# Macaron block with attention and mLSTM, then modulated sparse-attention layers

A Trainium2 kernel in raw Bass, and a series of changes to it. Each change is traced through the code, then its result is given.

`program` is traced twice, once to collect the list of weight chunks and once to fill one instruction queue per engine through `Queues.put`. Each queued instruction may raise its semaphore and return a token (semaphore, count), and a later instruction names such tokens in `w` to wait on them. Weights arrive by DMA in four `RAW` slots, are split into high and low parts in three `WH`/`WL` slots, and feed PE matmuls into eight PSUM banks. Small rings over `TS`, `ADA` and other SBUF tiles keep the token that frees each slot, while generators in `background` are advanced by `pump` so that their work is interleaved with the projections. Many SBUF tensors share addresses, and tokens or the order of tracing keep their lifetimes apart.

## The inputs

The reference program's inputs, by name, type and shape:

~~~text
x: float32 [1, 512, 1024]
ffn1_pre_g: float32 [1, 1024]
ffn1_w_gate: float32 [1, 1024, 2816]
ffn1_w_up: float32 [1, 1024, 2816]
ffn1_w_down: float32 [1, 2816, 1024]
ffn1_post_g: float32 [1, 1024]
mix_pre_g: float32 [1, 1024]
w_in: float32 [1, 1024, 10760]
conv_w: float32 [1, 4, 2048]
conv_b: float32 [1, 2048]
mlstm_i_bias: float32 [1, 4]
mlstm_f_bias: float32 [1, 4]
mlstm_head_g: float32 [1, 1024]
w_att_branch: float32 [1, 512, 1024]
w_mlstm_branch: float32 [1, 1024, 1024]
w_out: float32 [1, 1024, 1024]
mix_post_g: float32 [1, 1024]
ffn2_pre_g: float32 [1, 1024]
ffn2_w_gate: float32 [1, 1024, 2816]
ffn2_w_up: float32 [1, 1024, 2816]
ffn2_w_down: float32 [1, 2816, 1024]
ffn2_post_g: float32 [1, 1024]
c_2: float32 [1, 1024]
positions_2: int32 [1, 512]
ada_w_2: float32 [2, 1024, 6144]
ada_b_2: float32 [2, 6144]
norm1_g_2: float32 [2, 1024]
norm2_g_2: float32 [2, 1024]
attn_w_in_2: float32 [1, 1024, 2120]
attn_q_norm_g_2: float32 [1, 64]
attn_k_norm_g_2: float32 [1, 64]
idx_k_ln_g_2: float32 [1, 64]
idx_k_ln_b_2: float32 [1, 64]
attn_w_out_2: float32 [1, 1024, 1024]
conv_w_in_2: float32 [1, 1024, 3072]
conv_w_2: float32 [1, 3, 1024]
conv_w_out_2: float32 [1, 1024, 1024]
ffn_w_gate_2: float32 [2, 1024, 2816]
ffn_w_up_2: float32 [2, 1024, 2816]
ffn_w_down_2: float32 [2, 2816, 1024]
~~~

## The kernel

This version passes the check below. Parts that the changes do not touch are left out, as marked.

~~~python
from contextlib import ExitStack
import numpy as np
import concourse.bass as bass
from concourse import mybir
F32 = mybir.dt.float32
F32R = mybir.dt.float32r
I32 = mybir.dt.int32
ALU = mybir.AluOpType
ACT = mybir.ActivationFunctionType
AX = mybir.AxisListType
P = 128
T = 512
D = 1024
DK = D // P
FF = 2816
FK = FF // P
EPS = 1e-6
NEG = -3.0e38
MASKED = -1.0e30
NRAW = 4
NSPL = 3
INV_2PI = 0.15915494309189535
PI_A = 6.28125
PI_B = 1.9350051879882812e-03
PI_C = 3.0199157663446332e-07
PI = 3.141592653589793
ROUND = 12582912.0
SIN_MAX = 3.1415925
C_ID, C_ONE, C_EPS, C_INVF, C_LOW, C_TRI, C_B64, C_R1, C_R2, C_SEL = (
    0, 128, 256, 257, 260, 388, 516, 644, 676, 804)
C_N = 1316
# ... lines 32 to 61 left out
    def __init__(self, aps):
        self.aps, self.free, self.n = list(aps), [None] * len(aps), 0
    def take(self):
        i = self.n % len(self.aps)
        self.n += 1
        return i, self.aps[i], self.free[i]
class Queues:
    def __init__(self, sems):
        self.sems = sems
        self.ops = {e: [] for e in ("pe", "act", "dve", "pool", "sp")}
        self.count = {s: 0 for s in sems}
        self.seen = {e: {} for e in self.ops}
    def put(self, eng, fn, a, k, w, sem, step):
        q, seen = self.ops[eng], self.seen[eng]
        for t in w:
            if t is not None and seen.get(t[0], 0) < t[1]:
                seen[t[0]] = t[1]
                q.append(("wait", self.sems[t[0]], t[1]))
        if sem is None:
            q.append(("op", fn, a, k, None, 0))
            return None
        self.count[sem] += step
        q.append(("op", fn, a, k, self.sems[sem], step))
        return (sem, self.count[sem])
    def now(self):
        return [(s, self.count[s]) for s in ("pe", "act", "dve", "pool")]
    def run(self, eng, e):
        for op in self.ops[eng]:
            if op[0] == "wait":
                e.wait_ge(op[1], op[2])
            else:
                ins = op[1](*op[2], **op[3])
                if op[4] is not None:
                    ins.then_inc(op[4], op[5])
class Split:
    def __init__(self, hi, lo):
        self.hi, self.lo, self.tok, self.hi_tok = hi, lo, {}, {}
def program(nc, q, mem, A, out, cst, cs_tab, fm_tab, plan):
    chunks = []
    V, S, G, PE, SP = nc.vector, nc.scalar, nc.gpsimd, nc.tensor, nc.sync
    def dve(fn, *a, w=(), **k):
        return q.put("dve", fn, a, k, w, "dve", 1)
    def act(fn, *a, w=(), **k):
        return q.put("act", fn, a, k, w, "act", 1)
    def pool(fn, *a, w=(), **k):
        return q.put("pool", fn, a, k, w, "pool", 1)
    def mm(o, l, r, start, stop, w=(), done=False):
        return q.put("pe", PE.matmul, (o, l, r), dict(start=start, stop=stop), w, "pe" if done else None, 1)
    def tr(o, i, ident, w=(), done=False):
        return q.put("pe", PE.transpose, (o, i, ident), {}, w, "pe" if done else None, 1)
    def load(o, i, sem, w=(), eng="sp"):
        fn = SP.dma_start if eng == "sp" else G.dma_start
        return q.put(eng, fn, (o, i), {}, w, sem, 16)
    C = mem["C"]
# ... lines 116 to 118 left out
    TS = mem["TS"]
    PS = mem["PS"]
    VT, MOD, SM = mem["VT"], mem["MOD"], mem["SM"]
    bfree = [None] * 8
    def bank(b):
        return PS[:, b, :]
    st = dict(use=0, dma=0, spl=0, hold=False, pool=False)
    raw_tok, spl_tok, pe_done = {}, {}, {}
    RAW, WH, WL = mem["RAW"], mem["WH"], mem["WL"]
    def issue_dma(j):
        pieces, nk = plan[j]
        r = j % NRAW
        for c0, ap in pieces:
            n = ap.shape[1]
            tok = load(RAW[:, r, 0:nk, c0:c0 + n], ap.rearrange("(k p) n -> p k n", p=P), f"raw{r}",
                       w=[spl_tok.get(j - NRAW)])
        raw_tok[j] = tok
    def issue_split(j):
        pieces, nk = plan[j]
        r, s = j % NRAW, j % NSPL
        wd = max(c0 + ap.shape[1] for c0, ap in pieces)
        prev = pe_done.get(j - NSPL)
        t = act(S.activation, WH[:, s, 0:nk, 0:wd], RAW[:, r, 0:nk, 0:wd], ACT.Copy, w=[raw_tok[j], prev])
        e, fn = (pool, G.tensor_tensor) if st["pool"] else (dve, V.tensor_tensor)
        spl_tok[j] = e(fn, WL[:, s, 0:nk, 0:wd], RAW[:, r, 0:nk, 0:wd],
                         WH[:, s, 0:nk, 0:wd].bitcast(F32), ALU.subtract, w=[t, raw_tok[j], prev])
    def advance(i):
        while True:
            j = st["dma"]
            if j < len(plan) and j <= i + NRAW and (j < NRAW or j - NRAW in spl_tok):
                issue_dma(j)
                st["dma"] += 1
                continue
            j = st["spl"]
            if not st["hold"] and j < st["dma"] and j < i + NSPL and (j < NSPL or j - NSPL in pe_done):
                issue_split(j)
                st["spl"] += 1
                continue
            break
    def use(pieces, nk):
        i = st["use"]
        st["use"] += 1
        chunks.append((pieces, nk))
        if plan is None:
            return i, WH[:, 0], WL[:, 0], None
        advance(i)
        s = i % NSPL
        return i, WH[:, s], WL[:, s], spl_tok[i]
    def wslice(w, r0, nk, c0, n):
        return [(0, w[r0:r0 + nk * P, c0:c0 + n])]
    background = []
    def pump():
        for g in list(background):
            try:
                next(g)
            except StopIteration:
                background.remove(g)
    def drain():
        while background:
            pump()
    busy = [False] * 8
    def grab(pool_):
        while True:
            for b in pool_:
                if not busy[b]:
                    busy[b] = True
                    pool_.remove(b)
                    pool_.append(b)
                    return b
            yield
    def release(b, t):
        bfree[b] = t
        busy[b] = False
    def fm(pieces, nk, x, kt0, b, first=True, last=True, n=P):
        i, wh, wl, wt = use(pieces, nk)
        o = PS[0:n, b, :]
# ... lines 195 to 206 left out
        return t
    def fm_head(chs, x, each=None, after=None):
        used = [use(pieces, DK) for pieces, _ in chs]
        for k in range(DK):
# ... lines 211 to 241 left out
    XR, VS = mem["XR"], mem["VS"]
    def rows(ap):
        if len(ap.shape) == 2:
            return ap.rearrange("a (r c) -> (a r) c", c=P)
        return ap.rearrange("a j (r c) -> (a j r) c", c=P)
# ... lines 247 to 254 left out
    col, n_all, sizes, t_vs = {}, 0, [], [None] * 4
    def load_stage(g, eng):
        nonlocal n_all
        r = 0
# ... lines 259 to 274 left out
    IB, FB = mem["IB"], mem["FB"]
    load(IB[:, :], A["mlstm_i_bias"].rearrange("a h -> h a"), "ib", eng="pool")
    t_ib = load(FB[:, :], A["mlstm_f_bias"].rearrange("a h -> h a"), "ib", eng="pool")
    t_c2 = load(C[:, C_LOW:C_N], cst[:, C_LOW:C_N], "c2", eng="pool")
    def vec(name, k=0):
        c = col[name] + k
        return VT[:, c:c + 1]
# ... lines 282 to 285 left out
    CA, ADA, ASUM = mem["CA"], mem["ADA"], mem["ASUM"]
    ada = dict(n=0, sum=None, read=None, ca=None, mod=None)
    ada_in, ada_done = {}, {}
    def ada_load(m):
        if m < 192:
            c, k = (m // 8) % 12, m % 8
            ada_in[m] = load(ADA[:, m % 2, :], A["ada_w_2"][m // 96][k * P:(k + 1) * P, c * 512:(c + 1) * 512],
                             f"ada{m % 2}", w=[ada_done.get(m - 2)])
    def ada_step():
# ... lines 295 to 307 left out
        if m < 192:
            k = m % 8
            w = [ada_in[m], ada["ca"], ada["read"], ada["sum"]]
            if k == 0:
                t = pool(G.tensor_scalar, ASUM[:, :], ADA[:, m % 2, :], CA[:, 0:1], None, ALU.mult, w=w)
            else:
                src = ADA[:, m % 2, :]
                t = pool(G.tensor_scalar, src, src, CA[:, k:k + 1], None, ALU.mult, w=w)
                t = pool(G.tensor_tensor, ASUM[:, :], ASUM[:, :], src, ALU.add, w=[t])
            ada["sum"] = ada_done[m] = t
            ada_load(m + 2)
        ada["n"] += 1
    for m in range(2):
        ada_load(m)
    sq = Ring([TS[:, 4, :], TS[:, 5, :]])
    nt = Ring([TS[:, i, :] for i in range(4)])
    acc, diag, RC = TS[:, 6, :], TS[:, 7, :], mem["RC"]
    ss = dict(tok=None, n=0, free=None, pre=None, rc=None)
    x_tok = [None] * DK
    RB, CB = 4, 5
    def sqrt_table():
        ss["pre"] = act(S.activation, RC[:, 4:5], eps, ACT.Sqrt, w=[t_c, ss["pre"]])
    def sumsq(src, w, eng="dve"):
        if ss["n"] == 0:
            t0 = act(S.activation, acc, src, ACT.Square, w=list(w) + [ss["free"]])
            ss["tok"] = t0
            sqrt_table()
        else:
            i, ap, fr = sq.take()
            t0 = act(S.activation, ap, src, ACT.Square, w=list(w) + [fr])
            if ss["n"] == DK - 1:
                ss["last"] = i, ap, t0
            else:
                e, fn = (pool, G.tensor_tensor) if eng == "pool" else (dve, V.tensor_tensor)
                ss["tok"] = sq.free[i] = e(fn, acc, acc, ap, ALU.add, w=[t0, ss["tok"]])
        ss["n"] += 1
        return t0
    def column_sums(src, first, last, w):
        for tb in range(4):
            t = q.put("pe", PE.matmul, (PS[:, CB, tb:tb + 1], src[:, tb * P:(tb + 1) * P], ones[:, 0:1]),
                      dict(start=first and tb == 0, stop=last, skip_group_check=True),
                      list(w) + ([bfree[CB]] if first else []), "pe" if tb == 3 else None, 1)
        return t
    def rstd_rows():
        i, ap, t = ss["last"]
        column_sums(acc, True, False, [ss["tok"], t_c])
        t = column_sums(ap, False, True, [t])
        ss["free"], ss["n"] = t, 0
        sq.free[i] = t
        t = act(S.activation, RC[:, 0:4], PS[:, CB, 0:4], ACT.Sqrt, bias=eps, scale=1.0 / D, w=[t, ss["rc"]])
        bfree[CB] = t
        t = dve(V.reciprocal, RC[:, 0:4], RC[:, 0:4], w=[t])
        w = [t] + q.now()
        for tb in range(4):
            t = dve(V.tensor_scalar, diag[:, tb * P:(tb + 1) * P], ident, RC[:, tb:tb + 1], None, ALU.mult, w=w)
        ss["rc"] = t
        if plan is not None and st["use"] < len(plan):
            advance(st["use"])
        return t
    def rstd_bank(t):
        return mm(bank(RB), ones, diag, True, True, w=[t, bfree[RB]], done=True)
    def finish_rstd():
        return rstd_bank(rstd_rows())
    H = Split(HH, HL)
    def normed(t_r, gain, shift=None, t_g=None):
        def each(k):
            i, ap, fr = nt.take()
            t = dve(V.scalar_tensor_tensor, ap, X[:, k, :], gain(k), bank(RB), ALU.mult, ALU.mult, w=[t_r, t_g, x_tok[k], fr])
            bfree[RB] = t
            if shift is None:
                t2 = act(S.activation, HH[:, k, :], ap, ACT.Copy, w=[t])
            else:
                t2 = act(S.activation, HH[:, k, :], ap, ACT.Identity, bias=shift(k), w=[t])
            H.hi_tok[k] = t2
            hi = HH[:, k, :].bitcast(F32)
            if k % 2:
                if shift is not None:
                    t2 = act(S.activation, ap, ap, ACT.Identity, bias=shift(k), w=[t2])
                t3 = pool(G.tensor_tensor, HL[:, k, :], ap, hi, ALU.subtract, w=[t2, t])
            elif shift is None:
                t3 = dve(V.tensor_tensor, HL[:, k, :], ap, hi, ALU.subtract, w=[t2, t])
            else:
                t3 = dve(V.scalar_tensor_tensor, HL[:, k, :], ap, shift(k), hi, ALU.add, ALU.subtract, w=[t2, t])
            nt.free[i] = t3
            H.tok[k] = t3
        return each
    def scaled(k, src, w, gain):
        t = H.hi_tok[k] = act(S.activation, HH[:, k, :], src, ACT.Copy, scale=gain(k), w=w)
        t = H.tok[k] = dve(V.scalar_tensor_tensor, HL[:, k, :], src, gain(k), HH[:, k, :].bitcast(F32),
                           ALU.mult, ALU.subtract, w=[t] + list(w))
        return t
    def split_to(x, k, src, w, cols=slice(0, T)):
        hi, lo = x.hi[:, k, cols], x.lo[:, k, cols]
        t = act(S.activation, hi, src, ACT.Copy, w=w)
        t = dve(V.tensor_tensor, lo, src, hi.bitcast(F32), ALU.subtract, w=[t] + list(w))
        x.tok[k] = t
        return t
    HG = mem["HG"]
    def turn_vectors(g):
        c0, n = sizes[g]
        t = tr(PS[:, 7, c0:c0 + n], VS[0:n, g, :], C[0:n, C_ID:C_ID + n], w=[t_vs[g], t_c, bfree[7]], done=True)
        bfree[7] = dve(V.tensor_copy, VT[:, c0:c0 + n], PS[:, 7, c0:c0 + n], w=[t])
        return bfree[7]
    def turn_x(k):
        b = 1 + k % 4
        for tb in range(4):
            t = tr(PS[:, b, tb * P:(tb + 1) * P], XR[:, tb, k * P:(k + 1) * P], ident,
                   w=[t_x, t_c, bfree[b]], done=tb == 3)
        x_tok[k] = t
    t_v = turn_vectors(0)
    ada["ca"] = act(S.activation, CA[:, :], VT[:, col["c_2"]:col["c_2"] + 8], ACT.Silu, w=[t_v])
    for k in range(4):
        turn_x(k)
    if plan is not None:
        issue_split(0)
        st["spl"] = 1
    def first_tile(k):
        if k == 4 and plan is not None:
            st["hold"] = False
            advance(0)
        b = 1 + k % 4
        t = scaled(k, bank(b), [x_tok[k], t_v], lambda j: vec("ffn1_pre_g", j))
        t = x_tok[k] = dve(V.tensor_copy, X[:, k, :], bank(b), w=[x_tok[k]])
        bfree[b] = t
    def first_sums(k):
        sumsq(X[:, k, :], [x_tok[k]], "pool")
        if k < 4:
            turn_x(k + 4)
    U = Split(mem["UH"], mem["UL"])
    silu_r = Ring([TS[:, 0, :], TS[:, 1, :]])
    prod_r = Ring([TS[:, 2, :], TS[:, 3, :]])
    RS = TS[:, 8, :]
    def ffn_up(wg, wu, each, after=None, heads=2, scale=False, between=None):
        t = {}
        before = q.now()
        order = [(n, w) for n in range(FK) for w in range(2)]
        def chunk(n, w):
            return wslice((wg, wu)[w], 0, DK, n * P, P), (2 * n) % 4 + w
        for key, tok in zip(order, fm_head([chunk(*o) for o in order[:heads]], H, each, after)):
            t[key] = tok
        if scale:
            tr_ = rstd_rows()
            for n, w in order[heads:4]:
                c, b = chunk(n, w)
                t[n, w] = fm(c, DK, H, 0, b)
            tr_ = rstd_bank(tr_)
            t_rs = bfree[RB] = act(S.activation, RS, bank(RB), ACT.Copy, w=[tr_] + before)
        for i in range(2):
            silu_r.free[i], prod_r.free[i] = nt.free[i], nt.free[2 + i]
        for n in range(FK):
            for w in range(2):
                if (n, w) not in t:
                    c, b = chunk(n, w)
                    t[n, w] = fm(c, DK, H, 0, b)
            bg, bu = (2 * n) % 4, (2 * n) % 4 + 1
            i, s_ap, fr = silu_r.take()
            if scale:
                ts_ = bfree[bg] = dve(V.tensor_tensor, s_ap, bank(bg), RS, ALU.mult, w=[t[n, 0], fr, t_rs] + before)
                ts_ = act(S.activation, s_ap, s_ap, ACT.Silu, w=[ts_])
            else:
                ts_ = bfree[bg] = act(S.activation, s_ap, bank(bg), ACT.Silu, w=[t[n, 0], fr] + before)
            j, p_ap, fr = prod_r.take()
            if scale:
                tp = bfree[bu] = dve(V.tensor_tensor, p_ap, RS, bank(bu), ALU.mult, w=[t[n, 1], fr, t_rs])
                tp = dve(V.tensor_tensor, p_ap, p_ap, s_ap, ALU.mult, w=[ts_, tp])
            else:
                tp = bfree[bu] = dve(V.tensor_tensor, p_ap, s_ap, bank(bu), ALU.mult, w=[ts_, t[n, 1], fr])
            silu_r.free[i] = tp
            prod_r.free[j] = split_to(U, n, p_ap, [tp])
            if between and n == 3:
                between()
        for i in range(2):
            nt.free[i], nt.free[2 + i] = silu_r.free[i], prod_r.free[i]
    def ffn_down(wd, n, b):
        for c, nk in ((0, 8), (8, 8), (16, 6)):
            t = fm(wslice(wd, c * P, nk, n * P, P), nk, U, c, b, first=c == 0, last=c == 16)
        return t
    def keep_f(n, b, t, gain):
        t0 = act(S.activation, F16[:, n, :], bank(b), ACT.Copy, scale=gain(n), w=[t] + gk["hg"])
        bfree[b] = sumsq(bank(b), [t, t0])
    def residual_tile(t_r, k, on_pool):
        i, ap, fr = nt.take()
        t = dve(V.tensor_tensor, ap, F16[:, k, :], bank(RB), ALU.mult, w=[t_r, fr])
        bfree[RB] = t
        e, fn = (pool, G.tensor_tensor) if on_pool else (dve, V.tensor_tensor)
        nt.free[i] = x_tok[k] = e(fn, X[:, k, :], X[:, k, :], ap, ALU.add, w=[t])
    def ffn_first(each, after, heads, wg, wu, wd, post, between=None):
        ffn_up(wg, wu, each, after, heads, True, between)
        for n in range(DK):
            keep_f(n, n % 4, ffn_down(wd, n, n % 4), lambda k: HG[:, post + k:post + k + 1])
    def later_vectors():
        for g in range(1, 4):
            t = turn_vectors(g)
        gk["hg"] = []
        for j, name in enumerate(("ffn1_post_g", "ffn2_post_g")):
            gk["hg"].append(dve(V.tensor_scalar, HG[:, 8 * j:8 * j + 8], VT[:, col[name]:col[name] + 8], 0.5, None,
                                ALU.mult, w=[t]))
    gk = {}
    ffn_first(first_tile, first_sums, 1, A["ffn1_w_gate"][0], A["ffn1_w_up"][0], A["ffn1_w_down"][0], 0, later_vectors)
    t_r = finish_rstd()
    for k in range(DK):
        residual_tile(t_r, k, k % 3 > 0)
        sumsq(X[:, k, :], [x_tok[k]])
    t_r = finish_rstd()
    CS1, FMT = mem["CS1"], mem["FMT"]
    before = q.now()
    t_cs = load(CS1[0:32, :], cs_tab, "cs", w=before, eng="pool")
    t_fm = load(FMT[:, :], fm_tab, "fm", w=before, eng="pool")
    w_in = A["w_in"][0]
    SETS = mem["SETS"]
    set_free = [[], []]
    AT, ML, MG = Split(mem["ATH"], mem["ATL"]), Split(mem["MLH"], mem["MLL"]), Split(mem["MGH"], mem["MGL"])
    lb = Ring([0, 1])
    def lbank():
        return lb.take()[1]
    XB = [5, 6]
    def gates():
        ig, xf, nz, lf, cb = (TS[0:4, i, :] for i in range(5))
        t_ig = dve(V.tensor_scalar, ig, PS[0:4, gk["bi"], :], IB[:, 0:1], None, ALU.add, w=[gk["ti"], t_ib] + before)
        bfree[gk["bi"]] = t_ig
        t = dve(V.tensor_scalar, xf, PS[0:4, gk["bf"], :], FB[:, 0:1], None, ALU.add, w=[gk["tf"], t_ib])
        bfree[gk["bf"]] = t
        t1 = act(S.activation, nz, xf, ACT.Abs, w=[t])
        t1 = act(S.activation, nz, nz, ACT.Exp, scale=-1.0, w=[t1])
        t1 = act(S.activation, nz, nz, ACT.Ln, bias=C[0:4, C_ONE:C_ONE + 1], w=[t1])
        t = dve(V.scalar_tensor_tensor, lf, xf, 0.0, nz, ALU.min, ALU.subtract, w=[t1, t])
        t = dve(V.memset, xf, 1.0, w=[t])
        t = dve(V.tensor_tensor_scan, cb, xf, lf, 0.0, ALU.mult, ALU.add, w=[t])
        t_av = dve(V.tensor_tensor, ig, ig, cb, ALU.subtract, w=[t, t_ig])
        gk["mx"] = dve(V.tensor_tensor_scan, MX, ig, ig, 0.0, ALU.max, ALU.max, w=[t_av])
        t = dve(V.tensor_tensor, EM, cb, MX, ALU.add, w=[gk["mx"]])
        gk["em"] = act(S.activation, EM, EM, ACT.Exp, scale=-1.0, w=[t])
        for _ in range(8):
            yield
        b = yield from grab(XB)
        for sb in range(4):
            t = tr(PS[:, b, sb * 4:sb * 4 + 4], ig[:, sb * P:(sb + 1) * P], C[0:4, C_ID:C_ID + 4],
                   w=[t_av, bfree[b]], done=sb == 3)
# ... lines 546 to 548 left out
    MX, EM = TS[0:4, 7, :], TS[0:4, 8, :]
    AVT = mem["AVT"]
    gk["bi"], gk["bf"] = 7, 2
    gk["ti"], gk["tf"] = fm_head(
        [(wslice(w_in, 0, DK, 8704, P), gk["bi"]), (wslice(w_in, 0, DK, 8708, P), gk["bf"])],
        H, normed(t_r, lambda k: vec("mix_pre_g", k)))
    for e in ("pe", "act", "dve", "pool"):
        q.ops[e].append(("wait", q.sems["c2"], t_c2[1]))
    background.append(gates())
    pump()
    nt.free[0:4] = [None] * 4
    rope_t = Ring([TS[:, 5, :], TS[:, 6, :]])
    def rope_first(dst, t, tok, key):
        x = yield from grab(XB)
        t2 = mm(PS[0:32, x, :], C[0:32, C_R1:C_R1 + 32], dst[0:32, :], True, True, w=[t, bfree[x]], done=True)
        i, ap, fr = rope_t.take()
        t3 = dve(V.tensor_tensor, ap[0:32, :], PS[0:32, x, :], CS1[0:32, T:2 * T], ALU.mult, w=[t2, fr, t_cs] + before)
        release(x, t3)
        t4 = dve(V.tensor_tensor, dst[0:32, :], dst[0:32, :], CS1[0:32, 0:T], ALU.mult, w=[t, t2])
        t4 = dve(V.tensor_tensor, dst[0:32, :], dst[0:32, :], ap[0:32, :], ALU.add, w=[t4, t3])
        rope_t.free[i] = t4
        tok[key] = [t, t4]
    def to_tokens(dst, t, tok, key):
        b = yield from grab(XB)
        for tb in range(4):
            t2 = tr(PS[:, b, tb * P:(tb + 1) * P], dst[:, tb * P:(tb + 1) * P], ident, w=[t, bfree[b]], done=tb == 3)
        t2 = act(S.activation, dst, bank(b), ACT.Copy, w=[t2])
        release(b, t2)
        tok[key] = [t2]
    def att_project(hd, s, tok):
        free = set_free[s]
        for g in range(3):
            for which, base in ((0, 0), (1, 1536), (2, 3072)):
                key = 2 * g + which if which < 2 else 6 + g
                dst = SETS[:, s, key, :]
                b = lbank()
                t = fm(wslice(w_in, 0, DK, base + (4 * g + hd) * P, P), DK, H, 0, b)
                t = act(S.activation, dst, bank(b), ACT.Copy, w=[t] + free)
                bfree[b] = t
                background.append((rope_first if which < 2 else to_tokens)(dst, t, tok, key))
    sm_n = [0]
    def small():
        c = sm_n[0] % 32
        sm_n[0] += 1
        return SM[:, 2 * c:2 * c + 1]
    pt_r = Ring([TS[:, 3, :], TS[:, 4, :]])
    att = dict(s_free=[bfree[2], bfree[3], bfree[4]], p_free=None)
    SCALE = float(P) ** -0.5
    def attention(hd, s, tok):
# ... lines 598 to 600 left out
        for tb in range(4):
            W = (tb + 1) * P
# ... lines 603 to 740 left out
    for n in range(8):
# ... lines 742 to 745 left out
        drain()
    background.append(mlstm(3, 1, tok))
    wa, wm = A["w_att_branch"][0], A["w_mlstm_branch"][0]
    T1 = mem["T1"]
    before = q.now()
    gate_r = Ring([SETS[:, 0, 8, :], CS1[:, 0:T], CS1[:, T:2 * T]])
    t1_tok = []
    def gated_branch(n, gc, w, x, nk, b):
        t = fm(wslice(w_in, 0, DK, gc + n * P, P), DK, H, 0, b)
        i, ap, fr = gate_r.take()
        t = act(S.activation, ap, bank(b), ACT.Sigmoid, w=[t, fr] + before)
        bfree[b] = t
        b2 = lbank()
        t2 = fm(wslice(w, 0, nk, n * P, P), nk, x, 0, b2)
        return i, ap, t, b2, t2
    for n in range(DK):
        i, ap, t, b2, t2 = gated_branch(n, 8712, wa, AT, 4, lbank())
        t = dve(V.tensor_tensor, T1[:, n, :], ap, bank(b2), ALU.mult, w=[t, t2] + set_free[0] + before)
        gate_r.free[i] = bfree[b2] = t
        t1_tok.append(t)
    drain()
    before = q.now()
    gate_r = Ring([TS[:, i, :] for i in range(4)])
    for n in range(DK):
        i, ap, t, b2, t2 = gated_branch(n, 9736, wm, ML, 8, lbank())
# ... lines 771 to 774 left out
    w_out = A["w_out"][0]
    for n in range(DK):
        keep_f(n, n % 4, fm(wslice(w_out, 0, DK, n * P, P), DK, MG, 0, n % 4), lambda k: vec("mix_post_g", k))
    nt.free[0:4] = gate_r.free
    t_r = finish_rstd()
    def second_tile(k):
        residual_tile(t_r, k, False)
        scaled(k, X[:, k, :], [x_tok[k]], lambda j: vec("ffn2_pre_g", j))
    ffn_first(second_tile, lambda k: sumsq(X[:, k, :], [x_tok[k]], "pool"), 2, A["ffn2_w_gate"][0], A["ffn2_w_up"][0], A["ffn2_w_down"][0], 8)
    t_r = finish_rstd()
    for k in range(DK):
        residual_tile(t_r, k, k % 3 > 0)
        sumsq(X[:, k, :], [x_tok[k]])
    def mods(l, j, t):
        o = 96 + 16 * l + 8 * j
        sh, gt = 48 * l + 24 * j, 48 * l + 24 * j + 16
        g0 = col[("norm1_g_2", "norm2_g_2")[j]] + 8 * l
        t = dve(V.scalar_tensor_tensor, MOD[:, o:o + 8], MOD[:, sh + 8:sh + 16], 1.0, VT[:, g0:g0 + 8],
                ALU.add, ALU.mult, w=[t])
        return (t, lambda k: MOD[:, o + k:o + k + 1], lambda k: MOD[:, sh + k:sh + k + 1],
                lambda k: MOD[:, gt + k:gt + k + 1])
    while ada["n"] <= 192:
        ada_step()
    t_mod = ada["mod"]
    t_g, gain, shift, gate = mods(0, 0, t_mod)
    POSI = mem["POSI"]
    t_pos = load(POSI[:, :], A["positions_2"][0:1, :].to_broadcast([P, T]), "pos", w=q.now(), eng="pool")
    t_r = finish_rstd()
    w_att = A["attn_w_in_2"][0]
    head_banks = [lbank(), lbank()]
    head_toks = fm_head(list(zip([[(0, w_att[:, 2048:2112]), (64, w_att[:, 2048:2112])],
                                  wslice(w_att, 0, DK, 1536, P)], head_banks)),
                        H, normed(t_r, gain, shift, t_g))
    QT, KD, VV, QI, KI = mem["QT"], mem["KD"], mem["VV"], mem["QI"], mem["KI"]
    MASK, WI, SCW = mem["MASK"], mem["WI"], mem["SCW"]
    O = Split(mem["OH"], mem["OL"])
    B64 = C[:, C_B64:C_B64 + P]
    before = q.now()
    xr = Ring([TS[:, 0, :], TS[:, 1, :], ADA[:, 0, :], ADA[:, 1, :]])
    s2r = Ring([TS[:, 2, :], TS[:, 7, :], ASUM[:, :]])
    rr = Ring([TS[:, 3, :], TS[:, 4, :]])
    t_ki, t_qi, t_q, t_k, t_vv = {}, {}, {}, {}, {}
    def rope(x_ap, i, t_x_, dst, toks, key):
        b = yield from grab(XB)
        t = mm(bank(b), C[:, C_R2:C_R2 + P], x_ap, True, True, w=[t_x_, bfree[b]], done=True)
        j, ap, fr = rr.take()
        t2 = dve(V.tensor_tensor, ap, bank(b), sinT, ALU.mult, w=[t, fr, t_cs2])
        release(b, t2)
        t3 = pool(G.tensor_tensor, dst, x_ap, cosT, ALU.mult, w=[t, t_x_, t_cs2] + before)
        t3 = dve(V.tensor_tensor, dst, dst, ap, ALU.add, w=[t3, t2])
        rr.free[j] = xr.free[i] = t3
        xr_busy[i] = False
        toks[key] = t3
    xr_busy = [False] * 4
    def take_x():
        while xr_busy[xr.n % 4]:
            pump()
        i, x, fr = xr.take()
        xr_busy[i] = True
        return i, x, fr
    def project(c0, scale=1.0, head=None):
        if head is None:
            b = lbank()
            t = fm(wslice(w_att, 0, DK, c0, P), DK, H, 0, b)
        else:
            b, t = head_banks[head], head_toks[head]
        i, x, fr = take_x()
        t2 = act(S.activation, x, bank(b), ACT.Copy, scale=scale, w=[t, fr] + before)
        bfree[b] = t2
        return i, x, b, t, t2
    def index_key(i, x, t):
        xbk = yield from grab(XB)
        t2 = mm(bank(xbk), B64, x, True, True, w=[t, bfree[xbk]], done=True)
        t = dve(V.scalar_tensor_tensor, x, bank(xbk), -1.0 / 64.0, x, ALU.mult, ALU.add, w=[t2, t])
        release(xbk, t)
# ... lines 850 to 865 left out
    first_qi = project(1536, head=1)
    CS2 = mem["CS2"]
    pf, ang, kr, tmp = (mem["CST"][:, i, :] for i in range(4))
    cosT, sinT = CS2[:, 0, :], CS2[:, 1, :]
    t = dve(V.tensor_copy, pf, POSI[:, :], w=[t_pos] + before)
    t_pf = t
# ... lines 872 to 883 left out
    before = q.now()
    background.append(index_key(i, x, t_xi))
    for c in range(4):
        i, x, b, _, t = project(1536 + c * P) if c else first_qi
        background.append(rope(x, i, t, QI[:, c, :], t_qi, c))
        if c == 1:
            b = lbank()
            t = tm(wslice(w_att, 0, DK, 2112, 8), H, b, 8)
            t_wi = dve(V.tensor_scalar, WI[:, :], PS[:, b, 0:32], float(8 ** -0.5 * 64 ** -0.5), None, ALU.mult, w=[t] + before)
            bfree[b] = t_wi
    t_mask = [None] * 4
    tri = C[:, C_TRI:C_TRI + P]
    rel = Ring([TS[:, 5, :], TS[:, 6, :]])
    sring = Ring([2, 3, 4])
    M8 = mem["M8"]
    GT, EQ = TS[:, 8, :], SCW[:, 2, :]
    def indexer():
        while len(t_qi) < 4 or len(t_ki) < 1:
            yield
        t_mask[0] = dve(V.tensor_scalar, MASK[:, 0, 0:P], tri, MASKED, None, ALU.max, w=before)
        for tb in range(1, 4):
            W = (tb + 1) * P
            ts = slice(tb * P, (tb + 1) * P)
            sc, wk = SCW[:, 0, 0:W], SCW[:, 1, 0:W]
            for h in range(8):
                b = sring.take()[1]
                r = slice(64 * (h % 2), 64 * (h % 2) + 64)
                t = mm(PS[:, b, 0:W], QI[r, h // 2, ts], KI[r, 0:W], True, True, w=[t_qi[h // 2], t_ki[0], bfree[b]], done=True)
                wi = WI[:, tb * 8 + h:tb * 8 + h + 1]
                if h == 0:
                    ta = dve(V.tensor_scalar, sc, PS[:, b, 0:W], 0.0, wi, ALU.max, ALU.mult, w=[t, t_wi] + before)
                    bfree[b] = ta
                else:
                    j, ap, fr = rel.take()
                    t = act(S.activation, ap[:, 0:W], PS[:, b, 0:W], ACT.Relu, w=[t, fr] + before)
                    bfree[b] = t
                    ta = dve(V.scalar_tensor_tensor, sc, ap[:, 0:W], wi, sc, ALU.mult, ALU.add, w=[t, ta])
                    rel.free[j] = ta
                yield
            ta = dve(V.tensor_tensor, sc[:, W - P:W], sc[:, W - P:W], tri, ALU.add, w=[ta])
            src = sc
            for n in range(16):
                ta = dve(V.max, M8[:, :], src, w=[ta])
                if n < 15:
                    ta = dve(V.match_replace, wk, M8[:, :], src, -3.4e38, w=[ta])
                    src = wk
                if n % 2:
                    yield
            cnt, need = small(), small()
            thr = M8[:, 7:8]
            gt, eq, pf_ = GT[:, 0:W], EQ[:, 0:W], wk
            ta = dve(V.tensor_scalar, gt, sc, thr, None, ALU.is_gt, ALU.add, accum_out=cnt, w=[ta] + before)
            tn_ = dve(V.tensor_scalar, need, cnt, -1.0, 128.0, ALU.mult, ALU.add, w=[ta])
            te_ = dve(V.tensor_scalar, eq, sc, thr, None, ALU.is_equal, w=[ta])
            te_ = dve(V.tensor_tensor_scan, pf_, eq, eq, 0.0, ALU.add, ALU.bypass, w=[te_])
            te_ = dve(V.scalar_tensor_tensor, eq, pf_, need, eq, ALU.is_le, ALU.mult, w=[te_, tn_])
            te_ = dve(V.tensor_tensor, gt, gt, eq, ALU.add, w=[te_])
            t_mask[tb] = dve(V.tensor_scalar, MASK[:, tb, 0:W], gt, -1.0, -MASKED, ALU.add, ALU.mult, w=[te_])
            yield
    ix = indexer()
    background.append(ix)
    def q_tile(c, i, x, t, j, s2, t2):
        for tb in range(4):
            o = tb * 16 + 2 * c
            t2 = mm(PS[:, 7, o:o + 2], s2[:, tb * P:(tb + 1) * P], B64[:, 0:P:64], True, True, w=[t2, bfree[7]], done=tb == 3)
        s2r.free[j] = t_rq[0] = t2
        yield from rope(x, i, t, QT[:, c, :], t_q, c)
    def k_tile(c, i, x, t, j, s2, t2):
        xbk = yield from grab(XB)
        t2 = mm(bank(xbk), B64, s2, True, True, w=[t2, bfree[xbk]], done=True)
        t2 = act(S.activation, s2, bank(xbk), ACT.Sqrt, bias=eps, scale=1.0 / 64.0, w=[t2])
        release(xbk, t2)
        t2 = dve(V.reciprocal, s2, s2, w=[t2])
        t = dve(V.tensor_tensor, x, x, s2, ALU.mult, w=[t, t2])
        s2r.free[j] = t
        for _ in range(5):
            yield
        kt, tk = mem["KT"][:, c, :], {}
        yield from rope(x, i, t, kt, tk, 0)
        for j in range(2):
            src = kt[64 * j:64 * j + 64, :]
            dve(V.tensor_copy, KD[0:64, 2 * c + j, :], src, w=[tk[0]])
            t_k[2 * c + j] = dve(V.tensor_copy, KD[64:128, 2 * c + j, :], src, w=[tk[0]])
    def v_tile(c, x, i, t):
        b = yield from grab(XB)
        for tb in range(4):
            t2 = tr(PS[:, b, tb * P:(tb + 1) * P], x[:, tb * P:(tb + 1) * P], ident, w=[t, bfree[b]], done=tb == 3)
        t2 = act(S.activation, VV[:, :, c * P:(c + 1) * P], bank(b).rearrange("p (t n) -> p t n", t=4), ACT.Copy, w=[t2] + before)
        release(b, t2)
        xr.free[i] = t2
        xr_busy[i] = False
        t_vv[c] = t2
    t_rq = [None]
    for c in range(2):
        i, x, b, t, t2 = project(1280 + c * P)
        background.append(v_tile(c, x, i, t2))
    for fn, n, c0, gname in ((k_tile, 2, 1024, "attn_k_norm_g_2"), (q_tile, 8, 0, "attn_q_norm_g_2")):
        for c in range(n):
            i, x, b, t, t2 = project(c0 + c * P, vec(gname))
            j, s2, fr = s2r.take()
            t3 = act(S.activation, s2, bank(b), ACT.Square, w=[t, t2, fr] + before)
            bfree[b] = t3
            background.append(fn(c, i, x, t2, j, s2, t3))
    if ix in background:
        background.remove(ix)
    drain()
    background.append(ix)
    st["pool"] = False
    RQ = mem["RQ"]
    t = act(S.activation, RQ[:, :], PS[:, 7, 0:64], ACT.Sqrt, bias=eps, scale=1.0 / 64.0, w=[t_rq[0]])
    bfree[7] = t
    t = dve(V.reciprocal, RQ[:, :], RQ[:, :], w=[t])
    t_rqs = dve(V.tensor_scalar, RQ[:, :], RQ[:, :], 0.125, None, ALU.mult, w=[t])
    pr_r = Ring([mem["F17"][:, i, :] for i in range(8)])
    PT = [F16[:, 4 * i:4 * i + 4, :].rearrange("p s (a b t) -> p s a b t", a=2, b=2) for i in range(2)]
    pt_free = [None, None]
    before = q.now()
    def probs(tb, g, i4):
        h = 4 * g + i4
        W = (tb + 1) * P
        r = slice(64 * (h % 2), 64 * (h % 2) + 64)
        b = sring.take()[1]
        t = mm(PS[:, b, 0:W], QT[r, h // 2, tb * P:(tb + 1) * P], KD[r, g, 0:W], True, True,
               w=[t_q[h // 2], t_k[g], bfree[b]], done=True)
        j, ap, fr = pr_r.take()
        pr = ap[:, 0:W]
# ... lines 1010 to 1013 left out
        mx, l = small(), small()
        t = dve(V.tensor_reduce, mx, pr, AX.X, ALU.max, negate=True, w=[t])
        t = act(S.activation, pr, pr, ACT.Exp, bias=mx, accum_out=l, w=[t])
        t = dve(V.reciprocal, l, l, w=[t])
        t = pool(G.tensor_scalar, pr, pr, l, None, ALU.mult, w=[t])
        return j, ap, t
    def turned(tb, g, i4, j, ap, t):
        b = xb2.take()[1]
        for sb in range(tb + 1):
            t2 = tr(PS[:, b, sb * P:(sb + 1) * P], ap[:, sb * P:(sb + 1) * P], ident, w=[t, bfree[b]], done=sb == tb)
        pr_r.free[j] = t2
        t2 = act(S.activation, PT[g % 2][:, 0:tb + 1, i4 % 2, i4 // 2, :],
                 PS[:, b, 0:(tb + 1) * P].rearrange("p (s t) -> p s t", t=P), ACT.Copy, w=[t2, pt_free[g % 2]] + before)
        bfree[b] = t2
        return t2
    def values(tb, g, t):
        for par in range(2):
            for sb in range(tb + 1):
                t2 = mm(PS[64 * par:64 * par + 64, 7, 0:256], VV[:, sb, g * 64:(g + 1) * 64],
                        PT[g % 2][:, sb, par, :, :].rearrange("p b t -> p (b t)"), sb == 0, sb == tb,
                        w=[t, t_vv[g // 2], bfree[7]], done=par == 1 and sb == tb)
        t = t2
        for i2 in range(2):
            t = split_to(O, 2 * g + i2, PS[:, 7, i2 * P:(i2 + 1) * P], [t2, t], cols=slice(tb * P, (tb + 1) * P))
        bfree[7] = t
        pt_free[g % 2] = t2
# ... lines 1040 to 1042 left out
    AHEAD, LATE = 5, 3
# ... lines 1044 to 1056 left out
    def gated(n, b, t, gate_):
        x_tok[n] = dve(V.scalar_tensor_tensor, X[:, n, :], bank(b), gate_(n), X[:, n, :], ALU.mult, ALU.add, w=[t, x_tok[n]])
        bfree[b] = x_tok[n]
        sumsq(X[:, n, :], [x_tok[n]])
# ... lines 1061 to 1063 left out
    def ffn_second(l):
        t_g, gain, shift, gate = mods(l, 1, t_mod)
        ffn_up(A["ffn_w_gate_2"][l], A["ffn_w_up_2"][l], normed(finish_rstd(), gain, shift, t_g))
        for n in range(DK):
            t = ffn_down(A["ffn_w_down_2"][l], n, n % 4)
            gated(n, n % 4, t, gate)
# ... lines 1070 to 1072 left out
    CV = Split(mem["CVH"], mem["CVL"])
    wc = A["conv_w_in_2"][0]
    def three(n):
        return [wslice(wc, 0, DK, j * D + n * P, P) for j in (1, 2, 0)]
# ... lines 1077 to 1102 left out
    OUT = mem["OUT"]
    before = q.now()
    for tb in range(4):
# ... lines 1106 to 1112 left out
        t_out = load(out[0, tb * P:(tb + 1) * P, :], OUT[:, tb, :], "out", w=[t])
    q.ops["sp"].append(("wait", q.sems["out"], t_out[1]))
    return chunks
def build(nc, A, out, cst, cs_tab, fm_tab):
    with ExitStack() as ctx:
        base = 16512
        top = [base]
        def at(name, shape, dt, off):
            return nc.alloc_sbuf_tensor_at(name, shape, dt, offset=off)
        def new(name, shape, dt=F32):
            n = 4
            for s in shape[1:]:
                n *= s
            off = top[0]
            top[0] += (n + 31) // 32 * 32
            return at(name, shape, dt, off)
# ... lines 1129 to 1138 left out
        def over(name, shape, dt, off):
            mem[name] = at(name, shape, dt, uo + off)
# ... lines 1141 to 1146 left out
        over("SETS", [P, 2, 9, T], F32, 49152)
        over("FMT", [P, 3 * T], F32, 16384)
        over("T1", [P, 8, T], F32, 49152)
        over("CS1", [P, 2 * T], F32, 86016)
        over("MGH", [P, 8, T], F32R, 49152)
        over("MGL", [P, 8, T], F32R, 65536)
        over("CST", [P, 4, T], F32, 67712)
        over("QT", [P, 8, T], F32, 0)
        over("KD", [P, 4, T], F32, 16384)
        over("VV", [P, 4, 256], F32, 24576)
        over("QI", [P, 4, T], F32, 28672)
        over("KI", [P, T], F32, 36864)
        over("MASK", [P, 4, T], F32, 38912)
        over("WI", [P, 32], F32, 47104)
        over("RQ", [P, 64], F32, 47232)
        over("OH", [P, 8, T], F32R, 51328)
        over("OL", [P, 8, T], F32R, 67712)
        over("KT", [P, 2, T], F32, 51328)
        over("SCW", [P, 3, T], F32, 55424)
        over("CS2", [P, 2, T], F32, 84096)
        over("POSI", [P, T], I32, 0)
        over("CVH", [P, 8, T], F32R, 0)
        over("CVL", [P, 8, T], F32R, 16384)
        over("OUT", [P, 4, D], F32, 0)
        mem["RAW"] = new("RAW", [P, NRAW, DK, P])
        mem["WH"] = new("WH", [P, NSPL, DK, P], F32R)
        mem["WL"] = new("WL", [P, NSPL, DK, P], F32R)
        mem["C"] = new("C", [P, C_N])
        mem["TS"] = new("TS", [P, 9, T])
        mem["ADA"] = new("ADA", [P, 2, 512])
        mem["ASUM"] = new("ASUM", [P, 512])
        mem["RC"] = new("RC", [P, 8])
        mem["VT"] = new("VT", [P, 304])
# ... lines 1180 to 1187 left out
        mem["PS"] = ctx.enter_context(nc.psum_tensor("PS", [P, 8, 512], F32))
        names = ["pe", "act", "dve", "pool", "c", "c2", "x", "vs0", "vs1", "vs2", "vs3", "ib", "cs", "fm", "pos", "out", "ada0", "ada1"] + [f"raw{i}" for i in range(NRAW)]
        sems = {n: ctx.enter_context(nc.semaphore(f"s_{n}")) for n in names}
        plan = program(nc, Queues(sems), mem, A, out, cst, cs_tab, fm_tab, None)
# ... lines 1192 to 1195 left out
        def _(e):
            q.run("sp", e)
        @block.gpsimd
        def _(e):
            q.run("pool", e)
        @block.scalar
        def _(e):
            q.run("act", e)
        @block.vector
        def _(e):
            q.run("dve", e)
        @block.tensor
        def _(e):
            q.run("pe", e)
_INS = ['x', 'ffn1_pre_g', 'ffn1_w_gate', 'ffn1_w_up', 'ffn1_w_down', 'ffn1_post_g', 'mix_pre_g', 'w_in', 'conv_w',
# ... lines 1211 to 1215 left out
def kernel(**inputs):
# ... lines 1217 to 1220 left out
    for name in _INS:
        a = np.ascontiguousarray(inputs[name])
        arrays[f"in_{name}"] = a
        args[name] = nc.dram_tensor(f"in_{name}", a.shape, mybir.dt.from_np(a.dtype), kind="ExternalInput").ap()
    cst, cs_tab, fm_tab = constants()
    extra = []
    for name, a in (("const_tab", cst), ("const_rot", cs_tab), ("const_band", fm_tab)):
        arrays[name] = a
        extra.append(nc.dram_tensor(name, a.shape, F32, kind="ExternalInput").ap())
    out = nc.dram_tensor("out_x", (1, T, D), F32, kind="ExternalOutput").ap()
# ... lines 1231 to 1234 left out
~~~

## The check

Each version is built for the chip and then run in the instruction-level simulator with its race detector on. The run must end, and the outputs must be finite and agree with the reference within bounds. A version can fail by a data race (a PSUM bank conflict among them), a semaphore race, a deadlock, NaN or inf, wrong values, a read of memory that it has not written, or a refusal by the build. The simulator fills memory that was never written with NaN and refuses most reads of bytes that still belong to an earlier tile.

## Change 1, to the kernel above

This one passes the check and is taken as given; a later change starts from it.

~~~diff
--- before.py
+++ after.py
@@ -370,7 +370,8 @@
         return rstd_bank(rstd_rows())
     H = Split(HH, HL)
     def normed(t_r, gain, shift=None, t_g=None):
-        def each(k):
+        begun = {}
+        def begin(k):
             i, ap, fr = nt.take()
             t = dve(V.scalar_tensor_tensor, ap, X[:, k, :], gain(k), bank(RB), ALU.mult, ALU.mult, w=[t_r, t_g, x_tok[k], fr])
             bfree[RB] = t
@@ -379,6 +380,12 @@
             else:
                 t2 = act(S.activation, HH[:, k, :], ap, ACT.Identity, bias=shift(k), w=[t])
             H.hi_tok[k] = t2
+            begun[k] = i, ap, t, t2
+        def each(k):
+            for j in ((0, 1) if k == 0 else (k + 1,)):
+                if j < DK:
+                    begin(j)
+            i, ap, t, t2 = begun[k]
             hi = HH[:, k, :].bitcast(F32)
             if k % 2:
                 if shift is not None:
@@ -425,14 +432,18 @@
         if k == 4 and plan is not None:
             st["hold"] = False
             advance(0)
-        b = 1 + k % 4
-        t = scaled(k, bank(b), [x_tok[k], t_v], lambda j: vec("ffn1_pre_g", j))
-        t = x_tok[k] = dve(V.tensor_copy, X[:, k, :], bank(b), w=[x_tok[k]])
-        bfree[b] = t
+        for j in ((0, 1) if k == 0 else (k + 1,)):
+            if j < DK:
+                b = 1 + j % 4
+                bfree[b] = x_tok[j] = dve(V.tensor_copy, X[:, j, :], bank(b), w=[x_tok[j]])
+        scaled(k, X[:, k, :], [x_tok[k], t_v], lambda j: vec("ffn1_pre_g", j))
     def first_sums(k):
-        sumsq(X[:, k, :], [x_tok[k]], "pool")
+        late_sums(k)
         if k < 4:
             turn_x(k + 4)
+    def late_sums(k):
+        for j in ([k - 1] if k else []) + ([k] if k == DK - 1 else []):
+            sumsq(X[:, j, :], [x_tok[j]], "pool")
     U = Split(mem["UH"], mem["UL"])
     silu_r = Ring([TS[:, 0, :], TS[:, 1, :]])
     prod_r = Ring([TS[:, 2, :], TS[:, 3, :]])
@@ -491,6 +502,12 @@
         bfree[RB] = t
         e, fn = (pool, G.tensor_tensor) if on_pool else (dve, V.tensor_tensor)
         nt.free[i] = x_tok[k] = e(fn, X[:, k, :], X[:, k, :], ap, ALU.add, w=[t])
+    def residual(t_r):
+        for k in range(DK + 2):
+            if k < DK:
+                residual_tile(t_r, k, k % 3 > 0)
+            if k > 1:
+                sumsq(X[:, k - 2, :], [x_tok[k - 2]])
     def ffn_first(each, after, heads, wg, wu, wd, post, between=None):
         ffn_up(wg, wu, each, after, heads, True, between)
         for n in range(DK):
@@ -536,6 +553,7 @@
         t_av = dve(V.tensor_tensor, ig, ig, cb, ALU.subtract, w=[t, t_ig])
         gk["mx"] = dve(V.tensor_tensor_scan, MX, ig, ig, 0.0, ALU.max, ALU.max, w=[t_av])
         t = dve(V.tensor_tensor, EM, cb, MX, ALU.add, w=[gk["mx"]])
+        yield
         gk["em"] = act(S.activation, EM, EM, ACT.Exp, scale=-1.0, w=[t])
         for _ in range(8):
             yield
@@ -778,13 +796,13 @@
     nt.free[0:4] = gate_r.free
     t_r = finish_rstd()
     def second_tile(k):
-        residual_tile(t_r, k, False)
+        for j in ((0, 1) if k == 0 else (k + 1,)):
+            if j < DK:
+                residual_tile(t_r, j, False)
         scaled(k, X[:, k, :], [x_tok[k]], lambda j: vec("ffn2_pre_g", j))
-    ffn_first(second_tile, lambda k: sumsq(X[:, k, :], [x_tok[k]], "pool"), 2, A["ffn2_w_gate"][0], A["ffn2_w_up"][0], A["ffn2_w_down"][0], 8)
+    ffn_first(second_tile, late_sums, 2, A["ffn2_w_gate"][0], A["ffn2_w_up"][0], A["ffn2_w_down"][0], 8)
     t_r = finish_rstd()
-    for k in range(DK):
-        residual_tile(t_r, k, k % 3 > 0)
-        sumsq(X[:, k, :], [x_tok[k]])
+    residual(t_r)
     def mods(l, j, t):
         o = 96 + 16 * l + 8 * j
         sh, gt = 48 * l + 24 * j, 48 * l + 24 * j + 16
@@ -811,7 +829,7 @@
     B64 = C[:, C_B64:C_B64 + P]
     before = q.now()
     xr = Ring([TS[:, 0, :], TS[:, 1, :], ADA[:, 0, :], ADA[:, 1, :]])
-    s2r = Ring([TS[:, 2, :], TS[:, 7, :], ASUM[:, :]])
+    s2r = Ring([TS[:, 2, :], ASUM[:, :]])
     rr = Ring([TS[:, 3, :], TS[:, 4, :]])
     t_ki, t_qi, t_q, t_k, t_vv = {}, {}, {}, {}, {}
     def rope(x_ap, i, t_x_, dst, toks, key):
@@ -896,7 +914,7 @@
     rel = Ring([TS[:, 5, :], TS[:, 6, :]])
     sring = Ring([2, 3, 4])
     M8 = mem["M8"]
-    GT, EQ = TS[:, 8, :], SCW[:, 2, :]
+    GT, EQ = TS[:, 8, :], TS[:, 7, :]
     def indexer():
         while len(t_qi) < 4 or len(t_ki) < 1:
             yield
@@ -927,8 +945,7 @@
                 if n < 15:
                     ta = dve(V.match_replace, wk, M8[:, :], src, -3.4e38, w=[ta])
                     src = wk
-                if n % 2:
-                    yield
+                yield
             cnt, need = small(), small()
             thr = M8[:, 7:8]
             gt, eq, pf_ = GT[:, 0:W], EQ[:, 0:W], wk
@@ -1150,7 +1167,7 @@
         over("CS1", [P, 2 * T], F32, 86016)
         over("MGH", [P, 8, T], F32R, 49152)
         over("MGL", [P, 8, T], F32R, 65536)
-        over("CST", [P, 4, T], F32, 67712)
+        over("CST", [P, 4, T], F32, 67968)
         over("QT", [P, 8, T], F32, 0)
         over("KD", [P, 4, T], F32, 16384)
         over("VV", [P, 4, 256], F32, 24576)
@@ -1159,11 +1176,11 @@
         over("MASK", [P, 4, T], F32, 38912)
         over("WI", [P, 32], F32, 47104)
         over("RQ", [P, 64], F32, 47232)
-        over("OH", [P, 8, T], F32R, 51328)
-        over("OL", [P, 8, T], F32R, 67712)
-        over("KT", [P, 2, T], F32, 51328)
-        over("SCW", [P, 3, T], F32, 55424)
-        over("CS2", [P, 2, T], F32, 84096)
+        over("OH", [P, 8, T], F32R, 51584)
+        over("OL", [P, 8, T], F32R, 67968)
+        over("KT", [P, 2, T], F32, 51584)
+        over("SCW", [P, 2, T], F32, 47488)
+        over("CS2", [P, 2, T], F32, 84352)
         over("POSI", [P, T], I32, 0)
         over("CVH", [P, 8, T], F32R, 0)
         over("CVL", [P, 8, T], F32R, 16384)
~~~

## Change 2, to the kernel above

~~~diff
--- before.py
+++ after.py
@@ -338,8 +338,7 @@
             if ss["n"] == DK - 1:
                 ss["last"] = i, ap, t0
             else:
-                e, fn = (pool, G.tensor_tensor) if eng == "pool" else (dve, V.tensor_tensor)
-                ss["tok"] = sq.free[i] = e(fn, acc, acc, ap, ALU.add, w=[t0, ss["tok"]])
+                ss["tok"] = sq.free[i] = dve(V.tensor_tensor, acc, acc, ap, ALU.add, w=[t0, ss["tok"]])
         ss["n"] += 1
         return t0
     def column_sums(src, first, last, w):
@@ -349,11 +348,14 @@
                       list(w) + ([bfree[CB]] if first else []), "pe" if tb == 3 else None, 1)
         return t
     def rstd_rows():
-        i, ap, t = ss["last"]
-        column_sums(acc, True, False, [ss["tok"], t_c])
-        t = column_sums(ap, False, True, [t])
-        ss["free"], ss["n"] = t, 0
-        sq.free[i] = t
+        if ss["n"]:
+            i, ap, t = ss["last"]
+            column_sums(acc, True, False, [ss["tok"], t_c])
+            t = column_sums(ap, False, True, [t])
+            ss["free"], ss["n"] = t, 0
+            sq.free[i] = t
+        else:
+            t = ss["sums"]
         t = act(S.activation, RC[:, 0:4], PS[:, CB, 0:4], ACT.Sqrt, bias=eps, scale=1.0 / D, w=[t, ss["rc"]])
         bfree[CB] = t
         t = dve(V.reciprocal, RC[:, 0:4], RC[:, 0:4], w=[t])
@@ -418,6 +420,7 @@
     ada["ca"] = act(S.activation, CA[:, :], VT[:, col["c_2"]:col["c_2"] + 8], ACT.Silu, w=[t_v])
     for k in range(4):
         turn_x(k)
+    sqrt_table()
     if plan is not None:
         issue_split(0)
         st["spl"] = 1
~~~

The change puts every `sumsq` accumulation on the Vector engine, gives `rstd_rows` a branch that takes `ss["sums"]` when `ss["n"]` is zero, and calls `sqrt_table` once before the first split. Two things are to be checked: whether `rstd_rows` reads `ss["sums"]` only when it has been set, and whether each `ACT.Square` write to an `sq` slot waits for the Vector add that last read it.

No printed line assigns `ss["sums"]`, so the `else` branch of `rstd_rows` needs a key that does not exist. `ss["n"]` grows by one in each `sumsq` and returns to 0 only in `rstd_rows`. `keep_f`, the residual loops and `gated` each make eight calls per round; in `ffn_up` with `scale` they come through `after`, where a round short of eight would already leave the kernel's sum incomplete. The test `if ss["n"]:` therefore sees 8 and the old path runs.

The seven calls after the first take `TS[:, 4, :]` and `TS[:, 5, :]` in turn. Six of them store the Vector add's token in `sq.free[i]`; the last slot gets the PE token of `column_sums(ap, False, True, [t])`. The next `ACT.Square` into a slot waits on it as `fr`. For `acc`, each add waits on `t0` and `ss["tok"]`, the column sums wait on the last add, and the next round's first Square waits on `ss["free"]`.

The added `sqrt_table()` writes only `RC[:, 4:5]`, outside `RC[:, 0:4]`, and the following call waits on `ss["pre"]`.

Verdict: it passes the check.

Result: the version passed the check.

## Change 3, on top of change 1

This one passes the check and is taken as given; later changes start from it.

~~~diff
--- before.py
+++ after.py
@@ -522,9 +522,7 @@
     gk = {}
     ffn_first(first_tile, first_sums, 1, A["ffn1_w_gate"][0], A["ffn1_w_up"][0], A["ffn1_w_down"][0], 0, later_vectors)
     t_r = finish_rstd()
-    for k in range(DK):
-        residual_tile(t_r, k, k % 3 > 0)
-        sumsq(X[:, k, :], [x_tok[k]])
+    residual(t_r)
     t_r = finish_rstd()
     CS1, FMT = mem["CS1"], mem["FMT"]
     before = q.now()
@@ -544,11 +542,14 @@
         bfree[gk["bi"]] = t_ig
         t = dve(V.tensor_scalar, xf, PS[0:4, gk["bf"], :], FB[:, 0:1], None, ALU.add, w=[gk["tf"], t_ib])
         bfree[gk["bf"]] = t
+        yield
         t1 = act(S.activation, nz, xf, ACT.Abs, w=[t])
         t1 = act(S.activation, nz, nz, ACT.Exp, scale=-1.0, w=[t1])
         t1 = act(S.activation, nz, nz, ACT.Ln, bias=C[0:4, C_ONE:C_ONE + 1], w=[t1])
         t = dve(V.scalar_tensor_tensor, lf, xf, 0.0, nz, ALU.min, ALU.subtract, w=[t1, t])
         t = dve(V.memset, xf, 1.0, w=[t])
+        for _ in range(4):
+            yield
         t = dve(V.tensor_tensor_scan, cb, xf, lf, 0.0, ALU.mult, ALU.add, w=[t])
         t_av = dve(V.tensor_tensor, ig, ig, cb, ALU.subtract, w=[t, t_ig])
         gk["mx"] = dve(V.tensor_tensor_scan, MX, ig, ig, 0.0, ALU.max, ALU.max, w=[t_av])
@@ -1167,7 +1168,7 @@
         over("CS1", [P, 2 * T], F32, 86016)
         over("MGH", [P, 8, T], F32R, 49152)
         over("MGL", [P, 8, T], F32R, 65536)
-        over("CST", [P, 4, T], F32, 67968)
+        over("CST", [P, 4, T], F32, 67712)
         over("QT", [P, 8, T], F32, 0)
         over("KD", [P, 4, T], F32, 16384)
         over("VV", [P, 4, 256], F32, 24576)
~~~

## Change 4, on top of change 3

~~~diff
--- before.py
+++ after.py
@@ -432,11 +432,10 @@
         if k == 4 and plan is not None:
             st["hold"] = False
             advance(0)
-        for j in ((0, 1) if k == 0 else (k + 1,)):
-            if j < DK:
-                b = 1 + j % 4
-                bfree[b] = x_tok[j] = dve(V.tensor_copy, X[:, j, :], bank(b), w=[x_tok[j]])
-        scaled(k, X[:, k, :], [x_tok[k], t_v], lambda j: vec("ffn1_pre_g", j))
+        b = 1 + k % 4
+        t = x_tok[k]
+        x_tok[k] = dve(V.tensor_copy, X[:, k, :], bank(b), w=[t])
+        bfree[b] = scaled(k, bank(b), [t, t_v], lambda j: vec("ffn1_pre_g", j))
     def first_sums(k):
         late_sums(k)
         if k < 4:
@@ -830,7 +829,7 @@
     B64 = C[:, C_B64:C_B64 + P]
     before = q.now()
     xr = Ring([TS[:, 0, :], TS[:, 1, :], ADA[:, 0, :], ADA[:, 1, :]])
-    s2r = Ring([TS[:, 2, :], ASUM[:, :]])
+    s2r = Ring([TS[:, 2, :], TS[:, 7, :], ASUM[:, :]])
     rr = Ring([TS[:, 3, :], TS[:, 4, :]])
     t_ki, t_qi, t_q, t_k, t_vv = {}, {}, {}, {}, {}
     def rope(x_ap, i, t_x_, dst, toks, key):
@@ -915,7 +914,7 @@
     rel = Ring([TS[:, 5, :], TS[:, 6, :]])
     sring = Ring([2, 3, 4])
     M8 = mem["M8"]
-    GT, EQ = TS[:, 8, :], TS[:, 7, :]
+    GT, EQ = TS[:, 8, :], SCW[:, 2, :]
     def indexer():
         while len(t_qi) < 4 or len(t_ki) < 1:
             yield
@@ -1177,11 +1176,11 @@
         over("MASK", [P, 4, T], F32, 38912)
         over("WI", [P, 32], F32, 47104)
         over("RQ", [P, 64], F32, 47232)
-        over("OH", [P, 8, T], F32R, 51584)
-        over("OL", [P, 8, T], F32R, 67968)
-        over("KT", [P, 2, T], F32, 51584)
-        over("SCW", [P, 2, T], F32, 47488)
-        over("CS2", [P, 2, T], F32, 84352)
+        over("OH", [P, 8, T], F32R, 51328)
+        over("OL", [P, 8, T], F32R, 67712)
+        over("KT", [P, 2, T], F32, 51328)
+        over("SCW", [P, 3, T], F32, 55424)
+        over("CS2", [P, 2, T], F32, 84096)
         over("POSI", [P, T], I32, 0)
         over("CVH", [P, 8, T], F32R, 0)
         over("CVL", [P, 8, T], F32R, 16384)
~~~

The change makes `first_tile` copy to `X` and scale from the same PSUM bank, returns `TS[:, 7, :]` to `s2r`, and puts `EQ` in a three-slot `SCW` inside `OH`. Two things are to be checked: whether both engines' reads of `bank(b)` are safe together and covered by `bfree[b]`, and whether `indexer` finishes with `SCW` before `split_to` writes those bytes of `OH`.

`turn_x(k)` leaves one PE token in `x_tok[k]`, held here as `t`. The `tensor_copy` into `X` reads `bank(b)` on the Vector engine with `w=[t]`. `scaled` then queues `S.activation` on the same `bank(b)` with `w` equal to `[t, t_v]`, and `t_v` is a Vector copy queued before that `tensor_copy`. For `k` = 0 the bank is 1, and both engines may start once its four transposes are done, each reading 512 columns on 128 partitions. The Trainium skill's PSUM page states that two engines on one bank and quadrant at once collide, reads against reads included. `bfree[b]` is the token of the later Vector subtract, which covers both reads for the next refill but does not separate them from each other. The two reads of bank 1 are unordered.

`SCW` at 55424 covers `OH` tiles 2 to 4. `split_to` names no token of `indexer`, so whether they are kept apart depends on how far the generator has been advanced by then. Attention comes long after the first tile, so the bank collision is met first.

Verdict: it fails with a data race.

Result: the version failed with a data race.

~~~text
PsumBankConflict: PSUM bank conflict (core 0): DVE READ(PS) and the earlier Activation READ(PS) both use PSUM bank 1, partitions 0-31, and nothing orders them: the earlier instruction is Activation instruction #3 and engine DVE is only synchronized with Activation instructions through #2. Two engines may not access one 2048-byte PSUM bank within the same 32-partition quadrant at the same time, reads included and whether or not their bytes overlap (here partitions 0-127 on Activation and 0-127 on DVE): the bank is one single-ported RAM per partition and the hardware does not arbitrate. On trn2 the NEFF runs to completion and NRT reports TRAINIUM_NC_ERROR_TYPE_PSUM_COLLISION (NRT_EXEC_COMPLETED_WITH_ERR, code 1004), a colliding read can return corrupted data and a colliding Activation or DVE write is mostly dropped; measured for every pairing of a PE write, an Activation read or write and a DVE read or write in one block, clean across quadrants and across banks. Order the two with a semaphore wait, or put them on different banks. (neuron-cc's scheduler fences such pairs, in a pass concourse does not run; Tile serializes the accesses to each PSUM bank.)
[cut]
~~~

## Change 5, on top of change 3

~~~diff
--- before.py
+++ after.py
@@ -830,7 +830,7 @@
     B64 = C[:, C_B64:C_B64 + P]
     before = q.now()
     xr = Ring([TS[:, 0, :], TS[:, 1, :], ADA[:, 0, :], ADA[:, 1, :]])
-    s2r = Ring([TS[:, 2, :], ASUM[:, :]])
+    s2r = Ring([TS[:, 2, :], TS[:, 7, :], ASUM[:, :]])
     rr = Ring([TS[:, 3, :], TS[:, 4, :]])
     t_ki, t_qi, t_q, t_k, t_vv = {}, {}, {}, {}, {}
     def rope(x_ap, i, t_x_, dst, toks, key):
@@ -1177,11 +1177,11 @@
         over("MASK", [P, 4, T], F32, 38912)
         over("WI", [P, 32], F32, 47104)
         over("RQ", [P, 64], F32, 47232)
-        over("OH", [P, 8, T], F32R, 51584)
-        over("OL", [P, 8, T], F32R, 67968)
-        over("KT", [P, 2, T], F32, 51584)
-        over("SCW", [P, 2, T], F32, 47488)
-        over("CS2", [P, 2, T], F32, 84352)
+        over("OH", [P, 8, T], F32R, 51328)
+        over("OL", [P, 8, T], F32R, 67712)
+        over("KT", [P, 2, T], F32, 51328)
+        over("SCW", [P, 3, T], F32, 55424)
+        over("CS2", [P, 2, T], F32, 84096)
         over("POSI", [P, T], I32, 0)
         over("CVH", [P, 8, T], F32R, 0)
         over("CVL", [P, 8, T], F32R, 16384)
~~~

The change adds `TS[:, 7, :]` to `s2r`, enlarges `SCW` to three slots at 55424, and shifts `OH`, `OL`, `KT` and `CS2` down by 256 bytes. Two things are to be checked: whether `indexer` finishes with `SCW` before `split_to` writes those bytes of `OH`, and whether `indexer`'s use of `EQ` and the `s2r` users' use of `TS[:, 7, :]` are ordered apart.

`SCW` at 55424 begins 4096 bytes into `OH` at 51328, so slots 0 and 1, which `indexer` uses, are `OH` tiles 2 and 3. `values` gives `split_to` the waits `[t2, t]`, and no indexer token is among them. That place has no token of its own, but the `OH` writes belong to attention, after the projections.

The second place comes earlier. `EQ` is still `TS[:, 7, :]`, and `s2r` now hands out the same bytes as one of three slots, over eight consecutive `q_tile` takes. `ACT.Square` fills the slot, and four matmuls in `q_tile` read it; their token goes to `s2r.free[j]` and `t_rq[0]`, which in the printed lines only ACT instructions wait on. The `ALU.is_equal` write of `eq` has `w=[ta]`, a Vector token, and the `before` snapshot behind `ta` was taken ahead of these projections. `ix` sits in `background` in front of every `q_tile` and, unless it has ended by then, is taken out after the last is appended. The Vector wait inside `rope` stands behind those matmuls and cannot cover a write queued before it. The write of `eq` and the PE read of `TS[:, 7, :]` are unordered.

Verdict: it fails with a data race.

Result: the version failed with a data race.

~~~text
RaceCondition: Single-core race (core 0)
WRITE(TS_90) without proper synchronization with prior op READ(TS_90) which is PE instruction #6770, but this WRITE is only synchronized with PE instructions through #6751.
Prior Instruction I-17394 :  PE Matmult wait:S[s_act]>=731 out=[dt.float32@PS_set+3586:[[4096, 128], [1, 2]]] in=[dt.float32@C_89_set+516:[[1316, 128], [64, 2]], dt.float32@TS_90_set+3584:[[4608, 128], [1, 128]]] start_tensor_calc=True stop_tensor_calc=True tile_size=(128, 128) tile_position=(0, 0) 
[cut]
~~~
